# A change to a kernel

A Trainium2 kernel in raw Bass. Each change is traced through the code before it is run; then its result is given, and at the end why.

## The inputs

From the reference program:

~~~python
D_MODEL = 1024
BATCH = 1
SEQ = 512
DEPTH = 1
D_MIX = D_MODEL
D_HG = D_MIX // 2
HG_HEAD_DIM = 128
HG_HEADS = D_HG // HG_HEAD_DIM
D_RG = D_MIX - D_HG
RG_BLOCKS = 8
RG_BLOCK_DIM = D_RG // RG_BLOCKS
RG_CONV_W = 4
RG_CONV_LEFT = RG_CONV_W // 2
RG_C = 8.0
D_FF = 2816
CHUNK = 64
EPS = 1e-6
N_MOD = 9
IN_COLS = 5 * D_HG + 2 * D_RG
kernel_name = "hymba_hgrn2_rglru_macaron_adaln"
~~~

The reference program's inputs, by name, type and shape:

~~~text
x: float32 [1, 512, 1024]
c: float32 [1, 1024]
w_ada: float32 [1, 1024, 9216]
b_ada: float32 [1, 9216]
ffn1_norm: float32 [1, 1024]
ffn1_w1: float32 [1, 1024, 2816]
ffn1_w3: float32 [1, 1024, 2816]
ffn1_w2: float32 [1, 2816, 1024]
mix_norm: float32 [1, 1024]
w_in: float32 [1, 1024, 3584]
hg_lb_fwd: float32 [2, 512]
hg_lb_bwd: float32 [2, 512]
hg_out_norm: float32 [1, 128]
rg_conv_w: float32 [1, 4, 512]
rg_conv_b: float32 [1, 512]
rg_wa_fwd: float32 [1, 8, 64, 64]
rg_ba_fwd: float32 [1, 512]
rg_wx_fwd: float32 [1, 8, 64, 64]
rg_bx_fwd: float32 [1, 512]
rg_lam_fwd: float32 [1, 512]
rg_wa_bwd: float32 [1, 8, 64, 64]
rg_ba_bwd: float32 [1, 512]
rg_wx_bwd: float32 [1, 8, 64, 64]
rg_bx_bwd: float32 [1, 512]
rg_lam_bwd: float32 [1, 512]
w_out: float32 [1, 1024, 1024]
ffn2_norm: float32 [1, 1024]
ffn2_w1: float32 [1, 1024, 2816]
ffn2_w3: float32 [1, 1024, 2816]
ffn2_w2: float32 [1, 2816, 1024]
final_norm: float32 [1024]
~~~

## The kernel

This version passes the check below. Parts that the changes do not touch are left out, as marked.

~~~python
from contextlib import ExitStack
from itertools import islice
import numpy as np
import concourse.bass as bass
from concourse import mybir
F32 = mybir.dt.float32
F32R = mybir.dt.float32r
U8 = mybir.dt.uint8
ALU = mybir.AluOpType
ACT = mybir.ActivationFunctionType
P = 128
HALF = P // 2
T = 512
HT = T // 2
D = 1024
FF = 2816
KD = D // P
KF = FF // P
TC = T // P
HEADS = 4
RT = 4
N_MOD = 9
EPS = 1e-6
UNIT = KD * P
# ... lines 25 to 30 left out
PLAIN = 4
U_FFN1 = 0
U_DOWN1 = U_FFN1 + 2 * PLAIN
U_MIX = U_DOWN1 + KF
N_Z = 28
U_OUT = U_MIX + N_Z
# ... lines 37 to 40 left out
PAIRS = (KF - PLAIN) // 2
# ... lines 42 to 57 left out
DOWN_ROWS, MIX_ROWS = 40, 8
# ... lines 59 to 67 left out
def build(nc, xt, wu, ws, wada, c_rows, vecs_in, bd_in, consts_in, out):
    with ExitStack() as ctx:
        place = [nc.sbuf_base + (-nc.sbuf_base) % 64]
        def at(name, shape, dt, offset):
            n = int(np.prod(shape[1:])) * (1 if dt == U8 else 4)
            return nc.alloc_sbuf_tensor_at(name, shape, dt, offset=offset), offset + (n + 63) // 64 * 64
        def sb(name, shape, dt=F32):
            t, place[0] = at(name, shape, dt, place[0])
            return t
        def on_line(offset, phase):
            return offset + (phase - offset) % LINES
        def sem(name):
            return ctx.enter_context(nc.semaphore(name))
        x = sb("x", [P, KD, T])
        h_at = place[0]
        hhi = sb("hhi", [P, KD, T], F32R)
        hlo = sb("hlo", [P, KD, T], F32R)
# ... lines 85 to 92 left out
        whi, wlo = whiw[0][:, :, 0:UNIT], wlow[0][:, :, 0:UNIT]
        hi4, lo4 = (w[0][:, :, 0:UNIT].rearrange("p u (q n) -> p u q n", q=2) for w in (hi4w, lo4w))
        vecs = sb("vecs", [P, N_VEC])
        ident = sb("ident", [P, P])
        ones = sb("ones", [P, P])
        epst = sb("epst", [P, 1])
        cs32 = sb("cs32", [P, KD, COLUMNS])
        mods = sb("mods", [P, N_MOD * KD])
        scale = sb("scale", [P, 3 * KD])
        gates = sb("gates", [P, 3 * KD])
        rms = sb("rms", [P, TC])
        rinv = sb("rinv", [P, TC])
        tmp = sb("tmp", [P, 2, T])
        small = sb("small", [P, 136])
        sp4, nsp4 = small[:, 0:8], small[:, 8:16]
        lbm, omh = small[:, 16:24], small[:, 24:32]
# ... lines 109 to 114 stand in the diff
        raw2, off = at("raw2", [P, 2, UNIT], F32, off)
        rows, _ = at("rows", [P, 2, T], F32, off)
        sq, _ = at("sq", [P, 4, T], F32, arena + 2 * KF * T * 4)
        outt, _ = at("outt", [P, KD, T], F32, h_at)
        off = arena
        ghi2, _ = at("ghi2", [P, KF, T], F32R, off)
        forms, off = at("forms", [P, 4, 2, KD // 2 * HT], F32R, off + PLAIN * T * 4)
        xs, off = at("xs", [P, 2, T], F32, off)
        sraw_a0, off = at("sraw_a0", [P, 4, T], F32, off)
# ... lines 124 to 129 stand in the diff
        lox, off = at("lox", [P, 3, T], F32R, on_line(off, PHASE + 192))
        sraw_a = (sraw_a0, raw[:].rearrange("p u (q n) -> p (u q) n", q=2))
        sraw_b = (sraw_b0, sraw_b1)
        g2_at = on_line(off, PHASE)
        g2, off = at("g2", [P, KF, T], F32, g2_at)
        glo2, _ = at("glo2", [P, KF, T], F32R, g2_at)
        h32, t_at = at("h32", [P, KD, T], F32, g2_at + PLAIN * T * 4)
# ... lines 137 to 143 left out
        p1c, off = at("p1c", [P, 2, HT], F32, c_at)
        u2, off = at("u2", [P, HT], F32, off)
        u34, off = at("u34", [P, 2, HT], F32, off)
# ... lines 147 to 152 stand in the diff
        vn, off = at("vn", [P, TC, T], F32, off)
        pt, off = at("pt", [P, TC * TC, P], F32, off)
        w3, off = at("w3", [P, 2, 3, T], F32, off)
# ... lines 156 to 161 left out
        tot, off = at("tot", [P, 2, TC], F32, off)
        etot, off = at("etot", [P, 2, 2, TC], F32, off)
        lgend, off = at("lgend", [P, TC], F32, off)
        masks, _ = at("masks", [P, 5, 32], U8, off)
        fine, _ = at("fine", [P, TC, 32], F32, off + 192)
# ... lines 167 to 182 left out
        psum = ctx.enter_context(nc.psum_tensor("psum", [P, 8, T], F32))
        bank = [psum[:, b, :] for b in range(8)]
        def modq(q):
            return bank[6][:, 4 + 4 * q:8 + 4 * q]
# ... lines 187 to 195 stand in the diff
            return sq if n == 2 else sq2
        def half_sums(n, hf):
            return bank[6 + hf][:, 0:2]
        def half_rb(n, hf):
            return bank[6 + hf][:, 0:HT]
        def half_out(n, d, hf):
# ... lines 202 to 209 stand in the diff
            return X_AT[n] + d + 1 + 2 * hf
        def scaled(n, d):
            if n == 2 and d % 3 == 2:
                return csum[:, 0:T]
# ... lines 214 to 227 left out
        hi_done, lo_done, unit_used = sem("hi_done"), sem("lo_done"), sem("unit_used")
        ones_set, cs_done, small_done = sem("ones_set"), sem("cs_done"), sem("small_done")
        ada_added, mod_ready = sem("ada_added"), sem("mod_ready")
        cols_ready = sem("cols_ready")
        c_loaded, csr_loaded, csr_done = sem("c_loaded"), sem("csr_loaded"), sem("csr_done")
        sq_done, sq_added, sq_used = sem("sq_done"), sem("sq_added"), sem("sq_used")
        rms_done, rinv_done = sem("rms_done"), sem("rinv_done")
        rb_done, htmp_done = sem("rb_done"), sem("htmp_done")
        hhi_done, hlo_done = sem("hhi_done"), sem("hlo_done")
        zq_done, gelu_done = sem("zq_done"), sem("gelu_done")
        silu_done, gate_prod, ghi_done, glo_done = sem("silu_done"), sem("gate_prod"), sem("ghi_done"), sem("glo_done")
        half_done, x_part = sem("half_done"), sem("x_part")
# ... lines 240 to 244 left out
        g2hi_done, g2lo_done = sem("g2hi_done"), sem("g2lo_done")
        h32_done, t32_done, fhi_done, flo_done = sem("h32_done"), sem("t32_done"), sem("fhi_done"), sem("flo_done")
        x_ready, out_ready, stored = sem("x_ready"), sem("out_ready"), sem("stored")
# ... lines 248 to 253 stand in the diff
        rg_step, rg_scanned = sem("rg_step"), sem("rg_scanned")
        clamped, k_done, ln_done = sem("clamped"), sem("k_done"), sem("ln_done")
        cum_step, cum_ready, tot_ready, etot_done = sem("cum_step"), sem("cum_ready"), sem("tot_ready"), sem("etot_done")
# ... lines 257 to 265 left out
        def mod(name, i=0, n=1):
            m = MODS.index(name) * KD + i
            return mods[:, m:m + n]
        SHIFT = ("sh1", "sh2", "sh3")
        STEPS = 4 + len(LEVELS)
        COARSE = (3, 4)
        W = 32
# ... lines 273 to 321 left out
        def _(sp_):
# ... lines 323 to 339 left out
            def unit_pair(j):
                for s in range(2):
                    sp_.wait_ge(lo_done, 2 * j + (s - 1))
# ... lines 343 to 352 left out
            for n in range(2):
# ... lines 354 to 356 left out
                if n == 0:
                    sp_.wait_ge(lo_done, 5)
# ... lines 359 to 361 left out
                sp_.wait_ge(lo_done, u_down)
# ... lines 363 to 372 left out
                for d in range(KD):
                    sp_.wait_ge(out_ready, KD * hf + d + 1)
                    sp_.dma_start(out[d * P:(d + 1) * P, cols(hf)], outt[:, d, cols(hf)]).then_inc(stored, 16)
# ... lines 376 to 381 stand in the diff
                    pool.wait_ge(sq_done, SQUARES_AT[n] + 4)
                    nc.gpsimd.tensor_tensor(sq[:, 0:2, :], sq[:, 0:2, :], sq[:, 2:4, :], ALU.add).then_inc(sq_added, 1)
                    pool.wait_ge(sq_added, ADDED_AT[n] + 1)
                    nc.gpsimd.tensor_tensor(sq[:, 0, :], sq[:, 0, :], sq[:, 1, :], ALU.add).then_inc(sq_added, 1)
# ... lines 386 to 395 stand in the diff
                               ).then_inc(sum_loaded[s], 16)
            def long_sums(j, s):
                if not (opens(j) and s == 0):
                    pool.wait_ge(slo_done, 8 * j + (4 * s - 1))
                pool.wait_ge(sum_loaded[s], 16 * j + 16)
                nc.gpsimd.tensor_tensor(xs[:, 0, :], sraw_a[s][:, 2, :], sraw_a[s][:, 0, :], ALU.add).then_inc(xs_done, 1)
                pool.wait_ge(third_loaded[s], 16 * j + 16)
                pool.wait_ge(xs_done, 4 * j + (2 * s + 1))
                nc.gpsimd.tensor_tensor(xs[:, 1, :], xs[:, 0, :], sraw_b[s][:], ALU.add).then_inc(xs_done, 1)
# ... lines 405 to 417 stand in the diff
                    pool.wait_ge(ada_added, r - 3)
                pool.dma_start(ada[r % 4][:], wada[16 + r]).then_inc(ada_loaded[r % 4], 16)
            def down_rows(n):
                pool.wait_ge(slo_done, 4 * GROUPS * (n + 1))
                pool.dma_start(csr[:], c_rows).then_inc(csr_loaded, 16)
                first, behind = (0, DOWN_ROWS) if n == 0 else (DOWN_ROWS + MIX_ROWS, 8 * (N_MOD - 2))
                for r in range(first, behind):
# ... lines 425 to 427 left out
                    if r == 28:
                        add_squares(1, 0)
# ... lines 430 to 432 left out
            pool.wait_ge(unit_used, U_MIX)
            pool.wait_ge(sq_used, USED_AT[2])
# ... lines 435 to 443 left out
            for r in range(DOWN_ROWS, DOWN_ROWS + MIX_ROWS):
                load_row(r)
            for ct in range(RT):
# ... lines 447 to 454 stand in the diff
            add_squares(3, 1)
        @block.scalar
        def _(act):
            def hi(j, slot):
                act.wait_ge(raw_loaded[slot], 16 if isinstance(j, int) and j == 0 else 16 * j)
                if not (isinstance(j, int) and j == 0):
                    act.wait_ge(unit_used, 2 * j + (slot - 1))
                nc.scalar.activation(whi[:, slot, :], raw[:, slot, :], ACT.Copy).then_inc(hi_done, 1)
            def hi_u(u):
                if u < N_UNITS:
# ... lines 465 to 472 stand in the diff
            def root_half(n, hf):
                act.wait_ge(sq_used, USED_AT[n] + 3 + hf)
# ... lines 475 to 481 stand in the diff
                nc.scalar.activation(sq0[:, d, :], x[:, d, :], ACT.Square).then_inc(sq_done, 1)
            def hi_extra(slot):
                act.wait_ge(extra_loaded[slot], 16)
                nc.scalar.activation(whi2[:, slot, :], raw2[:, slot, :], ACT.Copy).then_inc(hi_done, 1)
            def h_copy(n, d):
                nc.scalar.activation(h32[:, d, :], scaled(n, d), ACT.Identity, bias=mod(SHIFT[n], d)).then_inc(h32_done, 1)
            def first_h(d):
                act.wait_ge(block_ready, 2 * (d // 2) + 1)
                act.wait_ge(htmp_done, d + 1)
                nc.scalar.activation(hhi[:, d, :], tmp[:, d % 2, :], ACT.Identity, bias=mod("sh1", d)).then_inc(hhi_done, 1)
            def rows_copy(q):
# ... lines 493 to 495 left out
                nc.scalar.activation(rows[:, q % 2, :], bank[4], ACT.Copy).then_inc(rows_copied, 1)
            def h_upper(n, d, hf=0):
                act.wait_ge(htmp_done, tile_at(n, d, hf))
                at_ = cols(hf) if n == 1 and d < 4 else slice(0, T)
                nc.scalar.activation(hhi[:, d, at_], scaled(n, d)[:, at_], ACT.Identity,
                                     bias=mod(SHIFT[n], d)).then_inc(hhi_done, 1)
            def turn(n, u):
# ... lines 503 to 512 left out
                if n == 1:
                    h_upper(n, 3, 0)
                    hi_u(u + 1)
                root_half(n, 1)
                if n == 1:
                    for d in range(KD):
                        h_upper(n, d, 1)
                        if d == 4:
                            hi_u(u + 2)
            def hi_second(slot):
                act.wait_ge(raw_loaded[slot], 32)
                act.wait_ge(unit_used, slot + 1)
                nc.scalar.activation(whi[:, slot, :], raw[:, slot, :], ACT.Copy).then_inc(hi_done, 1)
            def up_step(n, f, fp, i):
# ... lines 527 to 533 stand in the diff
                elif f:
                    hi_second(0)
                act.wait_ge(unit_used, 2 * j + 1)
                if n or f:
                    act.wait_ge(gate_prod, f + PLAIN * n)
                nc.scalar.activation(silu_of, bank[fp], ACT.Silu).then_inc(silu_done, 1)
                if is_last:
                    group_upper(PAIRS * n, 0, 0)
                    group_upper(PAIRS * n, 0, 1)
                elif not is_early:
                    hi(j + 1, 1)
                elif f:
                    hi_second(1)
                act.wait_ge(gate_prod, f + (PLAIN * n + 1))
                nc.scalar.activation(ghi2[:, f, :], g32_of, ACT.Copy).then_inc(ghi_done, 1)
            def group_upper(j, s, part):
                if opens(j) and s == 0:
                    if part < 2:
                        act.wait_ge(unit_used, DOWN_AT[j // PAIRS] - 1 + part)
                else:
                    act.wait_ge(prod_done, 14 * j + (7 * s - (5, 3, 1, 0)[part]))
                if part == 3:
                    act.wait_ge(third_loaded[s], 16 * j + 16)
                if part < 2:
                    act.wait_ge(sum_loaded[s], 16 * j + 16)
                    src, dst = sraw_a[s][:, 2 * part:2 * part + 2, :], hi4[:, part]
                elif part == 2:
                    act.wait_ge(xs_done, 4 * j + (2 * s + 2))
                    src, dst = xs[:], hix[:, 0:2, :]
                else:
                    src, dst = sraw_b[s][:], hix[:, 2, :]
                nc.scalar.activation(dst, src, ACT.Copy).then_inc(shi_done, 1)
            def first_copy(j, s):
# ... lines 567 to 569 left out
                nc.scalar.activation(p1c[:, s, :], sum_bank(0, s), ACT.Copy).then_inc(p1_copied, 1)
            def group_silu(j):
                act.wait_ge(prod_done, 14 * j + 7)
                if opens(j):
                    act.wait_ge(gate_prod, PLAIN * (j // PAIRS + 1))
                else:
                    act.wait_ge(g2_done, 2 * j)
                nc.scalar.activation(silu2[:, 0:HT], sum_bank(6, 0), ACT.Silu).then_inc(silu2_done, 1)
# ... lines 578 to 603 left out
            def ffn_up(n):
                j0 = PAIRS * n
# ... lines 606 to 683 left out
            def z_post(m):
# ... lines 685 to 692 left out
                src = z_bank(m)
# ... lines 694 to 700 left out
                else:
# ... lines 702 to 704 left out
                    slot = {"f": 0, "q": 1, "b": 2}[what]
                    nc.scalar.activation(w3[:, i % 2, slot, :], src, ACT.Tanh, scale=0.5).then_inc(z_evac, 1)
            def logs(h):
                if h:
                    act.wait_ge(cum_ready, 2 * h)
                for lane in range(2):
                    c = 4 * lane + h
                    act.wait_ge(clamped, 2 * h + lane + 1)
                    nc.scalar.activation(lg[:, 517 * lane:517 * lane + T], w3[:, h % 2, 2 * lane, :], ACT.Ln,
                                         bias=lbm[:, c:c + 1], scale=omh[:, c:c + 1]).then_inc(ln_done, 1)
                for lane in range(2):
# ... lines 716 to 718 left out
                    nc.scalar.activation(k, k, ACT.Identity, bias=omk[:, c:c + 1],
                                         scale=nomh[:, c:c + 1]).then_inc(k_done, 1)
            def gate_post(dr, ct):
# ... lines 722 to 725 left out
                nc.scalar.activation(ra[:, ct, :], bank[gate_bank(dr, ct)], ACT.Tanh, bias=half_b[:, gi:gi + 1],
                                     scale=0.5).then_inc(gate_evac, 1)
                nc.scalar.activation(ri[:, ct, :], bank[gate_bank(dr, ct) + 1], ACT.Tanh, bias=half_b[:, 8 + gi:9 + gi],
                                     scale=0.5).then_inc(gate_evac, 1)
                act.wait_ge(gate_evac, 2 * gi + 1)
                nc.scalar.activation(rt[:, ct, :], ra[:, ct, :], ACT.Tanh, bias=sp4[:, gi:gi + 1],
                                     scale=sp4[:, gi:gi + 1]).then_inc(tanh_done, 1)
# ... lines 733 to 739 left out
            def rg_exp(dr, ct):
                gi = RT * dr + ct
                act.wait_ge(tanh_done, gi + 1)
                nc.scalar.activation(ra[:, ct, :], ra[:, ct, :], ACT.Exp, bias=nsp4[:, gi:gi + 1],
                                     scale=nsp4[:, gi:gi + 1]).then_inc(a_done, 1)
# ... lines 745 to 771 left out
            def decay_far(h):
                act.wait_ge(qk_done, 10 * h + 2)
                act.wait_ge(etot_done, h + 1)
                for i, (e, lane, c, by) in enumerate(((0, 0, 3, 2), (1, 0, 0, 1), (1, 1, 0, 1), (0, 1, 3, 2))):
                    ins = nc.scalar.activation(far[:, i, :], qk[:, e, lane, c * P:(c + 1) * P], ACT.Copy,
                                               scale=etot[:, h % 2, lane, by:by + 1])
                ins.then_inc(far_done, 1)
            def block_copy(h, s):
# ... lines 780 to 782 left out
                src = score_bank(h, s)
# ... lines 784 to 787 left out
                else:
                    p4 = pt[:].rearrange("p (a b) t -> p a b t", a=TC)
                    dst = {1: p4[:, 0:2, 2:4, :], 2: p4[:, 2:4, 0:2, :], 3: pt[:, 0:16:5, :]}[s]
                    src = (src.rearrange("p (b t) -> p b t", b=4) if s == 3
# ... lines 792 to 802 left out
            def o_root(h):
                act.wait_ge(osum_done, h + 1)
                nc.scalar.activation(rms[:], sums(4), ACT.Sqrt, bias=epst[:],
                                     scale=1.0 / P).then_inc(orms_done, 1)
# ... lines 807 to 809 left out
            def y_upper(k):
# ... lines 811 to 815 left out
                src = hr[:, k, :] if k < RT else on[:, k - RT, :]
# ... lines 817 to 839 left out
            for r in range(HEADS):
# ... lines 841 to 849 left out
                for g, steps in enumerate(STEPS_AT[r == 3]):
# ... lines 851 to 891 left out
                    if r == 3:
                        if g and g % 2 == 0:
                            hi_u(U_OUT + g // 2 + 1)
                        if g == 1:
                            y_upper(2)
                            y_upper(3)
                        if g == 2:
                            y_upper(4)
# ... lines 900 to 918 stand in the diff
        def _(dve):
            def lo(j, slot):
                dve.wait_ge(hi_done, 2 * j + (slot + 1))
                nc.vector.tensor_tensor(wlo[:, slot, :], raw[:, slot, :], whi[:, slot, :],
                                        ALU.subtract).then_inc(lo_done, 1)
            def lo_u(u):
                if u < N_UNITS:
                    lo(u // 2, u % 2)
            def ada_row(r):
# ... lines 928 to 930 left out
                if k == 0 and r:
                    dve.wait_ge(mod_ready, r // 8)
                nc.vector.tensor_tensor_reduce(ada[r % 4][:], ada[r % 4][:], csr[:], 1.0, 0.0, ALU.mult, ALU.add,
                                               modt[:, k:k + 1]).then_inc(ada_added, 1)
                if k == 7:
                    j = r // 8 + 2
                    dve.wait_ge(ada_added, r + 1)
                    nc.vector.tensor_tensor(mods[:, 8 * j:8 * j + 8], modt[:],
                                            vecs[:, 8 * j + VEC["b_ada"]:8 * j + VEC["b_ada"] + 8], ALU.add).then_inc(mod_ready, 1)
            def add_first_squares(i):
                dve.wait_ge(sq_done, 4 * i + 4)
                a = 4 * i
                nc.vector.tensor_tensor(sq0[:, a:a + 2, :], sq0[:, a:a + 2, :], sq0[:, a + 2:a + 4, :], ALU.add
                                        ).then_inc(sq_added, 1)
                dve.wait_ge(sq_added, 2 * i + 1)
                nc.vector.tensor_tensor(sq0[:, a, :], sq0[:, a, :], sq0[:, a + 1, :], ALU.add).then_inc(sq_added, 1)
            def rows_add(q):
                dve.wait_ge(rows_done, 2 * q + 2)
                dve.wait_ge(rows_copied, q + 1)
                nc.vector.tensor_tensor(rows[:, q % 2, :], rows[:, q % 2, :], bank[5], ALU.add).then_inc(rows_added, 1)
# ... lines 951 to 957 left out
            def block_columns(q):
                if q == LAST:
                    dve.wait_ge(late_added, 4)
                    src = modt[:, 0:4]
                else:
                    dve.wait_ge(block_summed, q + 1)
                    src = modq(q)
# ... lines 965 to 979 left out
            def first_lower(d):
                dve.wait_ge(hhi_done, d + 1)
                nc.vector.scalar_tensor_tensor(hlo[:, d, :], tmp[:, d % 2, :], mod("sh1", d), hhi[:, d, :], ALU.add,
                                               ALU.subtract).then_inc(hlo_done, 1)
            def lower_extra(slot):
                dve.wait_ge(hi_done, 3 + slot)
                nc.vector.tensor_tensor(wlo2[:, slot, :], raw2[:, slot, :], whi2[:, slot, :], ALU.subtract
                                        ).then_inc(lo_done, 1)
# ... lines 988 to 993 left out
            def h_scaled(n, d, hf=0):
# ... lines 995 to 1000 left out
                elif n != 2 and d >= 2:
                    dve.wait_ge(hlo_done, tile_at(n, d - 2, 1 if d >= 4 else hf))
                by = scale[:, KD * n + d:KD * n + d + 1]
                if n == 2:
                    nc.vector.scalar_tensor_tensor(scaled(n, d), x[:, d, :], by, rb(n), ALU.mult, ALU.mult
                                                   ).then_inc(htmp_done, 1)
                elif d >= 4:
                    two = [t.rearrange("p (h t) -> p h t", h=2) for t in (tmp[:, d % 2, :], x[:, d, :])]
                    nc.vector.scalar_tensor_tensor(two[0], two[1], by, psum[:, 6:8, 0:HT], ALU.mult, ALU.mult
                                                   ).then_inc(htmp_done, 1)
# ... lines 1011 to 1016 stand in the diff
                nc.vector.scalar_tensor_tensor(hlo[:, d, at_], scaled(n, d)[:, at_], mod(SHIFT[n], d), hhi[:, d, at_], ALU.add,
                                               ALU.subtract).then_inc(hlo_done, 1)
            def first_turn(u):
# ... lines 1020 to 1025 left out
                lo_u(u)
# ... lines 1027 to 1034 left out
                lo_u(u + 1)
                for d in range(KD + 1):
                    if d == 6:
                        lo_u(u + 2)
                    if d < KD:
                        h_scaled(1, d, 1)
                    if d:
                        h_lower(1, d - 1, 1)
            def up_step(n, f, fp, i):
# ... lines 1044 to 1051 stand in the diff
                dve.wait_ge(silu_done, f + (PLAIN * n + 1))
                if after_first:
                    dve.wait_ge(glo_done, f + PLAIN * n)
                nc.vector.tensor_tensor(g32_of, silu_of, bank[2 + fp], ALU.mult).then_inc(gate_prod, 1)
                if is_last:
                    group_lower(PAIRS * n, 0, 1)
                elif after_first:
                    lo(j + 1, 1)
                dve.wait_ge(ghi_done, f + (PLAIN * n + 1))
                nc.vector.tensor_tensor(glo2[:, f, :], g32_of, ghi2[:, f, :], ALU.subtract).then_inc(glo_done, 1)
            def update(n, d, src):
                if n == 1:
                    dve.wait_ge(unit_used, U_OUT + max(OUT_BLOCKS.index((KD - 1, d)) // 8 + 1, 5 + (d > 1)))
                else:
                    dve.wait_ge(unit_used, DOWN_AT[n // 2] + HALF_UNITS
                                + (0 if d < 4 else PAIR_UNITS + d - 3))
                nc.vector.scalar_tensor_tensor(x[:, d, :], src, gates[:, KD * n + d:KD * n + d + 1], x[:, d, :],
                                               ALU.mult, ALU.add).then_inc(x_ready, 1)
            def update_part(n, d):
                dve.wait_ge(unit_used, DOWN_AT[n // 2] + HALF_UNITS + PAIR_UNITS)
                nc.vector.scalar_tensor_tensor(x[:, d, :], bank[d - 4], gates[:, KD * n + d:KD * n + d + 1], x[:, d, :],
                                               ALU.mult, ALU.add).then_inc(x_part, 1)
            def update_half(n, d, hf):
                if hf == 0:
                    dve.wait_ge(half_done, n + d - 5)
                else:
                    dve.wait_ge(unit_used, DOWN_AT[n // 2] + HALF_UNITS + PAIR_UNITS + d - 3)
                dve.wait_ge(x_part, n + d - 5)
                nc.vector.scalar_tensor_tensor(x[:, d, cols(hf)], half_out(n + 1, d, hf), gates[:, KD * n + d:KD * n + d + 1],
                                               x[:, d, cols(hf)], ALU.mult, ALU.add).then_inc(x_ready, 1)
            def gate_columns(n):
                dve.wait_ge(mod_ready, (1, 4, 7)[n])
                nc.vector.tensor_scalar(gates[:, KD * n:KD * n + KD], mod(("g1", "g2", "g3")[n], 0, KD), (0.5, 1.0, 0.5)[n], None,
                                        ALU.mult).then_inc(cols_ready, 1)
            def scale_columns(n):
                dve.wait_ge(mod_ready, (3, 6)[n - 1])
# ... lines 1088 to 1120 left out
            def group_lower(j, s, part):
# ... lines 1122 to 1124 left out
                if part < 2:
                    src, up, dst = sraw_a[s][:, 2 * part:2 * part + 2, :], hi4[:, part], lo4[:, part]
                elif part == 2:
                    src, up, dst = xs[:], hix[:, 0:2, :], lox[:, 0:2, :]
                else:
                    src, up, dst = sraw_b[s][:], hix[:, 2, :], lox[:, 2, :]
# ... lines 1131 to 1165 left out
            def token_sum(i, a, b):
                f, t = FORM_ORDER[i]
                dst = t32[:, t, :].rearrange("p (k t) -> p k t", t=HT)
# ... lines 1169 to 1203 left out
            def ffn_up(n):
                j0 = PAIRS * n
# ... lines 1206 to 1297 left out
            def convolve(ct):
                dve.wait_ge(z_evac, ct + 1)
                dve.wait_ge(rxp_zero, 2)
                for j in range(4):
                    tap = vec("conv_w", 4 * j + ct)
                    src = rxp[:, ct, j:j + T]
# ... lines 1304 to 1333 left out
            def z_post(m):
                what, i = Z_UNITS[m]
                lo_u(U_MIX + m + 2)
                if what in "qg":
                    dst = w3[:, i % 2, 1, :] if what == "q" else sg[:, i, :]
# ... lines 1339 to 1407 left out
            def mask_in_block(h, s):
# ... lines 1409 to 1411 left out
                src = score_bank(h, s)[:, 0:TC * W].rearrange("p (b t) -> p b t", b=TC)
# ... lines 1413 to 1435 left out
            def y_lower(k):
                dve.wait_ge(yhi_done, k + 1)
                src = hr[:, k, :] if k < RT else on[:, k - RT, :]
# ... lines 1439 to 1467 left out
            for r in range(HEADS):
# ... lines 1469 to 1543 left out
                else:
                    o_norm(2)
                    lo_u(U_OUT + 4)
            y_lower(6)
            rms_inverse(3, orms_done, orinv_done)
# ... lines 1549 to 1561 stand in the diff
                if d < KD:
# ... lines 1563 to 1568 stand in the diff
                if d == 0:
                    dve.wait_ge(rb_done, ROOTS_AT[3] + hf + 1)
                nc.vector.scalar_tensor_tensor(outt[:, d, cols(hf)], x[:, d, cols(hf)], vec("norm3", d), half_rb(3, hf),
# ... lines 1572 to 1585 left out
        def _(pe):
            def three(dst, slot, col, rhi, rlo, start, stop, up=whi, low=wlo):
                a, b = up[:, slot, col:col + P], low[:, slot, col:col + P]
                nc.tensor.matmul(dst, a, rhi, start=start, stop=False)
                nc.tensor.matmul(dst, a, rlo, start=False, stop=False)
# ... lines 1591 to 1606 stand in the diff
                for s in range(2):
                    pe.wait_ge(lo_done, 2 * j + (s + 1))
                    if not (isinstance(f, int) and f < 2) or n:
                        pe.wait_ge((silu_done, gate_prod)[s], f + (PLAIN * n - 1))
                    for k in range(KD):
                        ins = three(bank[2 * s + fp], s, k * P, hhi[:, k, :], hlo[:, k, :], k == 0, k == KD - 1)
                    ins.then_inc(unit_used, 1)
            def down_unit(n, half, slot, rhs, first, last, wait_for):
                wait_for()
                for t in range(2):
                    rhi, rlo = rhs(t)
                    for d in range(4):
                        ins = three(bank[(4, 0)[half] + d], slot, (4 * t + d) * P, rhi, rlo, first and t == 0,
                                    last and t == 1 and (half == 0 or d >= 2))
                ins.then_inc(unit_used, 1)
            def rhs_of(n, k):
                return lambda t: tuple(g[:, bass.ds(k + t, 1), :].rearrange("p a t -> p (a t)") for g in (ghi2, glo2))
            def product(j, s, i):
                first = opens(j)
                if i == 0:
                    if not first:
                        pe.wait_ge((silu2_done, g2_done)[s], 2 * j - 1)
                    elif s:
                        pe.wait_ge(gate_prod, PLAIN * (j // PAIRS + 1))
# ... lines 1631 to 1638 left out
                if i == 4 and first and s == 0:
                    pe.wait_ge(gate_prod, PLAIN * (j // PAIRS + 1))
# ... lines 1641 to 1644 left out
                dst = sum_bank(i, s)
# ... lines 1646 to 1663 left out
            def ffn_down(n):
                u0 = DOWN_AT[n]
                behind = PAIRS * (n + 1)
# ... lines 1667 to 1677 left out
                def wait_second():
                    pe.wait_ge(lo_done, u + 1)
                    pe.wait_ge(g2_done, 2 * behind)
                down_unit(n, 1, u % 2, rhs_of(n, 0), True, False, wait_second)
                with pe.Fori(0, (PAIR_UNITS - 3) // 2) as i:
                    for s in range(2):
                        v = u + 1 + s
                        def wait_in(v=v):
                            pe.wait_ge(lo_done, 2 * i + (v + 1))
                        down_unit(n, 1, v % 2, rhs_of(n, 4 * i + (2 + 2 * s)), False, False, wait_in)
                for s in range(2):
                    v = u0 + HALF_UNITS + PAIR_UNITS - 2 + s
                    def wait_pair(v=v):
                        pe.wait_ge(lo_done, v + 1)
# ... lines 1692 to 1695 left out
                def last_blocks(d, hf, ks):
                    v = unit_of(d)
                    if (d, hf) == (7, 1):
                        pe.wait_ge(x_ready, x_at(norm, 6))
# ... lines 1700 to 1703 left out
                for d in (4, 5):
                    pe.wait_ge(lo_done, unit_of(d) + 1)
                    for k in range(8):
                        rhi, rlo = rhs_of(n, KF - 8 + k)(0)
                        ins = three(bank[d - 4], unit_of(d) % 2, k * P, rhi, rlo, False, k == 7)
                    ins.then_inc(unit_used, 1)
                    if d == 4:
                        norm_sums(norm, 0)
                for d in (6, 7):
                    pe.wait_ge(lo_done, unit_of(d) + 1)
                    last_blocks(d, 0, range(8)).then_inc(half_done, 1)
                    if d == 7:
                        norm_sums(norm, 1)
                last_blocks(6, 1, range(4))
                half_sums_of(norm, 0)
                last_blocks(6, 1, range(4, 8)).then_inc(unit_used, 1)
# ... lines 1720 to 1739 stand in the diff
                for slot in (2, 3):
                    for c in (2 * hf, 2 * hf + 1):
                        ins = nc.tensor.matmul(half_sums(n, hf)[:, c % 2:c % 2 + 1], squares(n)[:, slot, c * P:(c + 1) * P], ones[:, 0:1],
                                               start=False, stop=(slot == 3), skip_group_check=True)
                ins.then_inc(sq_used, 1)
# ... lines 1745 to 1751 left out
            def keep_busy(b, n):
                for _ in range(n):
                    nc.tensor.matmul(bank[b][:, 0:P], ident[:], ones[:], start=True, stop=True)
# ... lines 1755 to 1759 left out
            def norm_rb(n):
                pe.wait_ge(rinv_done, ROOTS_AT[n] + 1)
                spread_roots(rb(n)).then_inc(rb_done, 1)
# ... lines 1763 to 1832 left out
            def z_half(m, part, hf=0):
# ... lines 1834 to 1837 left out
                if what == "v":
# ... lines 1839 to 1841 left out
                    for c in range(TC) if i >= 2 else (2 * hf, 2 * hf + 1):
                        dst, cc = bank[V_BANK[c]], slice(c * P, (c + 1) * P)
# ... lines 1844 to 1860 left out
            def gate_sums(dr, ct):
# ... lines 1862 to 1869 left out
                for w in range(2):
                    for a in (0, HALF):
                        b = a if w == 0 else HALF - a
                        src = (xc[:, ct, :], xsw[:, gi % 2, :])[w]
# ... lines 1874 to 1876 left out
            def scores(h, s):
# ... lines 1878 to 1884 left out
                dst = score_bank(h, s)
# ... lines 1886 to 1939 left out
            def out_blocks(first, behind):
                for n in range(first, behind):
                    k, o = OUT_BLOCKS[n]
                    u = U_OUT + n // 8
                    if n % 8 == 0:
                        pe.wait_ge(lo_done, u + 1)
                    if n == OUT_BLOCKS.index((0, 6)):
                        pe.wait_ge(on_done, HEADS)
                    if n == 0:
                        pe.wait_ge(z_evac, EVACS[-1])
                        pe.wait_ge(gate_evac, 16)
                    if n == OUT_BLOCKS.index((0, 4)):
                        evac_wait(pe, 3, STEPS - 1)
                    if o == 0:
                        pe.wait_ge(y_ready, k + 1)
                    ins = three(bank[o], u % 2, n % 8 * P, yhi[:, k, :], ylo[:, k, :], k == 0, k == KD - 1)
                    if n % 8 == 7:
                        ins.then_inc(unit_used, 1)
# ... lines 1958 to 1991 left out
            o_rb(2)
            pv(3)
            out_blocks(24, 26)
# ... lines 1995 to 2009 stand in the diff
            half_sums_of(3, 1)
            keep_busy(2, 4)
            half_rb_of(3, 1)
# ... lines 2013 to 2019 left out
def _quarters(w):
    b = w[:, PLAIN * P:].reshape(2, KD // 2, P, PAIRS, 2, P).transpose(3, 4, 0, 2, 1, 5).reshape(PAIRS, 2, 2, P, T)
# ... lines 2022 to 2081 left out
~~~

## The check

Each version is built for the chip and then run in the instruction-level simulator with its race detector on. The run must end, and the outputs must be finite and agree with the reference within bounds. A version can fail by a data race, a semaphore race, a deadlock, NaN or inf, wrong values, a read of memory that it has not written, or a refusal by the build. The simulator fills memory that was never written with NaN and refuses most reads of bytes that still belong to an earlier tile.

## Change 1, to the kernel above

~~~diff
--- before.py
+++ after.py
@@ -109,6 +109,9 @@
         nomh, omk = small[:, 120:128], small[:, 128:136]
         half_b, half_gain = small[:, 56:72], small[:, 72:73]
         modt = sb("modt", [P, KD])
+        sh_parts = sb("sh_parts", [P, KD, 2], F32R)
+        sh_pair = sb("sh_pair", [P, 2, 2])
+        sh_sum = sb("sh_sum", [P, 2])
         arena = on_line(place[0], PHASE)
         off = arena
         early, off = at("early", [P, BLOCKS, KD, T], F32, off)
@@ -124,6 +127,7 @@
         sraw_b0, off = at("sraw_b0", [P, T], F32, off)
         sraw_b1, off = at("sraw_b1", [P, T], F32, off)
         csr, _ = at("csr", [P, D], F32, off - 4 * D)
+        uhi, ulo = (at(f"u{part}", [P, KD, T], F32R, arena + (PLAIN + KD * p) * T * 4)[0] for p, part in enumerate(("hi", "lo")))
         ada = tuple(at(f"ada{i}", [P, D], F32, a)[0] for i, a in
                     enumerate((off - 12 * D, off - 8 * D, off, off + 4 * D)))
         hix, off = at("hix", [P, 3, T], F32R, on_line(off, PHASE + 64))
@@ -147,6 +151,8 @@
         csum, off = at("csum", [P, 2 * T], F32, off)
         silu2, off = at("silu2", [P, 2 * T], F32, off)
         silu_of, g32_of = silu2[:, 0:T], csum[:, 0:T]
+        third_of = p1c[:].rearrange("p u t -> p (u t)")
+        rb_sb = csum[:, T:2 * T]
         yhi, _ = at("yhi", [P, KD, T], F32R, h_at)
         ylo, _ = at("ylo", [P, KD, T], F32R, h_at + KD * T * 4)
         off = arena
@@ -187,9 +193,9 @@
         def of_block(t, q):
             return t[:, 0:2 * KD].rearrange("p (m d) -> p m d", m=2)[:, :, 2 * q:2 * q + 2]
         def sums(n):
-            return bank[(6, 7, 0, 7, 7)[n]][:, 0:TC]
+            return bank[(6, 7, 4, 7, 7)[n]][:, 0:TC]
         def rb(n):
-            return bank[(7, 7, 1, 7, 7)[n]]
+            return bank[(7, 7, 5, 7, 7)[n]]
         def cols(hf):
             return slice(hf * HT, hf * HT + HT)
         def squares(n):
@@ -202,8 +208,10 @@
             return bank[(4, 5, 3, 4)[2 * hf + d - 6]][:, 0:HT]
         V_BANK = (2, 5, 3, 4)
         SQUARES_AT = (0, 8, 18, 26)
-        ADDED_AT = (0, 4, 7, 11)
-        USED_AT = (0, 3, 7, 10)
+        ADDED_AT = (0, 4, 7, 13)
+        USED_AT = (0, 3, 7, 8)
+        SLOT2 = (0, 1, 2, 3, 2, 3, 1, 3)
+        FREED2 = (0, 0, 0, 0, 1, 1, 2, 3)
         ROOTS_AT = (0, 1, 3, 4)
         X_AT = (0, 0, 10, 18)
         def x_at(n, d, hf=0):
@@ -248,6 +256,10 @@
         masks_set = sem("masks_set")
         v_copied, z_evac, rxp_zero = sem("v_copied"), sem("z_evac"), sem("rxp_zero")
         conv_step, xc_ready = sem("conv_step"), sem("xc_ready")
+        uhi_done, ulo_done = sem("uhi_done"), sem("ulo_done")
+        sh_hi_done, sh_lo_done, sh_multiplied = sem("sh_hi_done"), sem("sh_lo_done"), sem("sh_multiplied")
+        sh_copied, sh_added, first_scaled = sem("sh_copied"), sem("sh_added"), sem("first_scaled")
+        rb_copied = sem("rb_copied")
         xsw_loaded = [sem(f"xsw_loaded{i}") for i in range(2)]
         gates_summed, gate_evac, tanh_done, a_done = sem("gates_summed"), sem("gate_evac"), sem("tanh_done"), sem("a_done")
         a2_done, one_a2, root_done = sem("a2_done"), sem("one_a2"), sem("root_done")
@@ -376,6 +388,13 @@
             sp_.wait_ge(stored, 16 * 2 * KD)
         @block.gpsimd
         def _(pool):
+            def add_third_squares():
+                for i, (dst, src, behind) in enumerate(((slice(0, 2), slice(2, 4), 4), (0, 1, 4), (2, 3, 6), (0, 2, 6),
+                                                        (0, 1, 7), (0, 3, 8))):
+                    pool.wait_ge(sq_done, SQUARES_AT[2] + behind)
+                    if i:
+                        pool.wait_ge(sq_added, ADDED_AT[2] + i)
+                    nc.gpsimd.tensor_tensor(sq[:, dst, :], sq[:, dst, :], sq[:, src, :], ALU.add).then_inc(sq_added, 1)
             def add_squares(n, part):
                 sq = squares(n)
                 if part == 0:
@@ -386,10 +405,6 @@
                 else:
                     pool.wait_ge(sq_done, SQUARES_AT[n] + 6)
                     nc.gpsimd.tensor_tensor(sq[:, 0, :], sq[:, 0, :], sq[:, 1, :], ALU.add).then_inc(sq_added, 1)
-                    if n == 2:
-                        pool.wait_ge(sq_done, SQUARES_AT[n] + 7)
-                        pool.wait_ge(sq_added, ADDED_AT[n] + 3)
-                        nc.gpsimd.tensor_tensor(sq[:, 0, :], sq[:, 0, :], sq[:, 2, :], ALU.add).then_inc(sq_added, 1)
             def add_fourth(j, s):
                 pool.wait_ge(base_loaded[s], 32 * j + 32)
                 pool.dma_start(sraw_a[s][:, 1:3, :], twice(quarter(j, s, 3)), accum_op=ALU.add
@@ -405,13 +420,13 @@
             def up_sums(n):
                 j0 = PAIRS * n
                 add_fourth(j0, 0)
+                long_sums(j0, 0)
                 add_fourth(j0, 1)
-                long_sums(j0, 0)
                 with pool.Fori(j0, j0 + PAIRS - 1) as j:
+                    long_sums(j, 1)
                     add_fourth(j + 1, 0)
-                    long_sums(j, 1)
+                    long_sums(j + 1, 0)
                     add_fourth(j + 1, 1)
-                    long_sums(j + 1, 0)
                 long_sums(j0 + PAIRS - 1, 1)
             def load_row(r):
                 if r % (DOWN_ROWS + MIX_ROWS) >= 4:
@@ -447,8 +462,7 @@
                 square_a(0, ct)
             for ct in range(RT):
                 square_a(1, ct)
-            add_squares(2, 0)
-            add_squares(2, 1)
+            add_third_squares()
             up_sums(1)
             down_rows(1)
             add_squares(3, 0)
@@ -465,8 +479,19 @@
                     hi(u // 2, u % 2)
             def square(n, d):
                 act.wait_ge(x_ready, x_at(n, d))
-                act.wait_ge(sq_used, USED_AT[n] + (d >= 4))
-                nc.scalar.activation(squares(n)[:, d % 4, :], x[:, d, :], ACT.Square).then_inc(sq_done, 1)
+                if n == 2 and d >= 4:
+                    act.wait_ge(sq_added, ADDED_AT[n] + FREED2[d])
+                else:
+                    act.wait_ge(sq_used, USED_AT[n] + (d >= 4))
+                slot = SLOT2[d] if n == 2 else d % 4
+                nc.scalar.activation(squares(n)[:, slot, :], x[:, d, :], ACT.Square).then_inc(sq_done, 1)
+            def u_upper(d):
+                act.wait_ge(x_ready, x_at(2, d))
+                nc.scalar.activation(uhi[:, d, :], x[:, d, :], ACT.Copy, scale=scale[:, 2 * KD + d:2 * KD + d + 1]
+                                     ).then_inc(uhi_done, 1)
+            def shift_upper():
+                act.wait_ge(mod_ready, 5)
+                nc.scalar.activation(sh_parts[:, :, 0], mod("sh3", 0, KD), ACT.Copy).then_inc(sh_hi_done, 1)
             def square_half(n, d, hf):
                 act.wait_ge(x_ready, x_at(n, d, hf))
                 nc.scalar.activation(squares(n)[:, d % 4, cols(hf)], x[:, d, cols(hf)], ACT.Square).then_inc(sq_done, 1)
@@ -475,7 +500,7 @@
                 nc.scalar.activation(rms[:, 2 * hf:2 * hf + 2], half_sums(n, hf), ACT.Sqrt, bias=epst[:],
                                      scale=1.0 / D).then_inc(rms_done, 1)
             def root(n):
-                act.wait_ge(sq_used, USED_AT[n] + 3)
+                act.wait_ge(sq_used, USED_AT[n] + (1 if n == 2 else 3))
                 nc.scalar.activation(rms[:], sums(n), ACT.Sqrt, bias=epst[:], scale=1.0 / D).then_inc(rms_done, 1)
             def first_square(d):
                 act.wait_ge(x_loaded[d // 2], 16)
@@ -527,7 +552,15 @@
                 j = (U_FFN1, U_FFN2)[n] // 2 + 2 * i + fp
                 is_early = n == 0 and f < 2
                 is_last = f == PLAIN - 1
-                if is_last:
+                if n and f == 0:
+                    act.wait_ge(first_scaled, 1)
+                    act.wait_ge(sh_added, 1)
+                    nc.scalar.activation(silu_of, silu_of, ACT.Silu, bias=sh_sum[:, 0:1]).then_inc(silu_done, 1)
+                    hi(j + 2, 0)
+                    act.wait_ge(gate_prod, PLAIN + 1)
+                    nc.scalar.activation(ghi2[:, f, :], g32_of, ACT.Copy).then_inc(ghi_done, 1)
+                    return
+                if is_last or n and f == 1:
                     pass
                 elif not is_early:
                     hi(j + 1, 0)
@@ -900,19 +933,25 @@
                             y_upper(5)
             o_copy(3)
             y_upper(6)
+            shift_upper()
             o_root(3)
             hi_u(U_OUT + 5)
             y_upper(7)
             for d in range(KD):
                 if d in (0, 2, 4):
                     hi_u(U_OUT + 6 + d // 2)
-                if d == KD - 1:
-                    hi_u(U_OUT + 9)
+                u_upper(d)
                 square(2, d)
+            hi_u(U_OUT + 9)
             root(2)
+            hi_u(U_OUT + 10)
             for d in range(KD):
                 h_upper(2, d)
                 h_copy(2, d)
+                if d == 0:
+                    nc.scalar.activation(rb_sb, rb(2), ACT.Copy).then_inc(rb_copied, 1)
+                if d == 4:
+                    hi_u(U_OUT + 11)
             ffn_up(1)
             ffn_down(1)
         @block.vector
@@ -1011,6 +1050,14 @@
                 else:
                     nc.vector.scalar_tensor_tensor(tmp[:, d % 2, cols(hf)], x[:, d, cols(hf)], by, half_rb(n, hf), ALU.mult,
                                                    ALU.mult).then_inc(htmp_done, 1)
+            def u_lower(d):
+                dve.wait_ge(uhi_done, d + 1)
+                nc.vector.scalar_tensor_tensor(ulo[:, d, :], x[:, d, :], scale[:, 2 * KD + d:2 * KD + d + 1], uhi[:, d, :], ALU.mult,
+                                               ALU.subtract).then_inc(ulo_done, 1)
+            def shift_lower():
+                dve.wait_ge(sh_hi_done, 1)
+                nc.vector.tensor_tensor(sh_parts[:, :, 1], mod("sh3", 0, KD), sh_parts[:, :, 0], ALU.subtract
+                                        ).then_inc(sh_lo_done, 1)
             def h_lower(n, d, hf=0):
                 dve.wait_ge(hhi_done, tile_at(n, d, hf))
                 at_ = cols(hf) if n == 1 and d < 4 else slice(0, T)
@@ -1044,8 +1091,27 @@
                 j = (U_FFN1, U_FFN2)[n] // 2 + 2 * i + fp
                 after_first = n or f
                 is_last = f == PLAIN - 1
+                if n and f == 0:
+                    dve.wait_ge(sh_multiplied, 2)
+                    nc.vector.tensor_copy(sh_pair[:], psum[:, 6:8, 0:2]).then_inc(sh_copied, 1)
+                    dve.wait_ge(rb_copied, 1)
+                    nc.vector.tensor_tensor(silu_of, rb_sb, bank[0], ALU.mult).then_inc(first_scaled, 1)
+                    dve.wait_ge(sh_copied, 1)
+                    nc.vector.tensor_tensor(sh_sum[:], sh_pair[:, :, 0], sh_pair[:, :, 1], ALU.add).then_inc(sh_added, 1)
+                    nc.vector.tensor_tensor(third_of, rb_sb, bank[2], ALU.mult).then_inc(first_scaled, 1)
+                    dve.wait_ge(first_scaled, 2)
+                    dve.wait_ge(sh_added, 1)
+                    dve.wait_ge(silu_done, PLAIN + 1)
+                    nc.vector.scalar_tensor_tensor(g32_of, third_of, sh_sum[:, 1:2], silu_of, ALU.add, ALU.mult
+                                                   ).then_inc(gate_prod, 1)
+                    lo(j + 2, 0)
+                    dve.wait_ge(ghi_done, PLAIN + 1)
+                    nc.vector.tensor_tensor(glo2[:, f, :], g32_of, ghi2[:, f, :], ALU.subtract).then_inc(glo_done, 1)
+                    return
                 if is_last:
                     group_lower(PAIRS * n, 0, 0)
+                elif n and f == 1:
+                    pass
                 elif after_first:
                     lo(j + 1, 0)
                 dve.wait_ge(unit_used, 2 * j + 2)
@@ -1549,13 +1615,19 @@
             o_norm(3)
             lo_u(U_OUT + 5)
             y_lower(7)
+            shift_lower()
             gate_columns(1)
             scale_columns(2)
             dve.wait_ge(cols_ready, 4)
             for d in range(KD):
                 if d in (0, 4, 7):
                     lo_u(U_OUT + (6 if d == 0 else 7 if d == 4 else 8))
+                if d == KD - 1:
+                    u_lower(d - 1)
                 update(1, d, bank[d])
+                if 0 < d < KD - 1:
+                    u_lower(d - 1)
+            u_lower(KD - 1)
             lo_u(U_OUT + 9)
             rms_inverse(2, rms_done, rinv_done, ROOTS_AT[2])
             for d in range(KD + 1):
@@ -1563,6 +1635,8 @@
                     h_scaled(2, d)
                 if d:
                     h_lower(2, d - 1)
+                if d in (2, 6):
+                    lo_u(U_OUT + 10 + d // 4)
             ffn_up(1)
             ffn_down(1)
             def final(d, hf):
@@ -1591,16 +1665,35 @@
                 return nc.tensor.matmul(dst, b, rhi, start=False, stop=stop)
             def up_step(n, f, fp, i):
                 j = (U_FFN1, U_FFN2)[n] // 2 + 2 * i + fp
-                if isinstance(f, int) and f == 0:
-                    for t in range(KD + 2):
-                        for s, k in ((0, t), (1, t - 2)):
+                if n and f == 0:
+                    for s in range(2):
+                        pe.wait_ge(lo_done, 2 * j + 1 + s)
+                        for k in range(KD):
+                            if s == 0:
+                                if k == KD - 1:
+                                    third_norm_sums()
+                                pe.wait_ge(ulo_done, k + 1)
+                            three(bank[2 * s], s, k * P, uhi[:, k, :], ulo[:, k, :], k == 0, k == KD - 1)
+                        pe.wait_ge(sh_lo_done, 1)
+                        for k in range(KD):
+                            nc.tensor.matmul(bank[6 + s][:, 0:2], whi[:, s, k * P:k * P + P], sh_parts[:, k, :], start=k == 0,
+                                             stop=False)
+                            ins = nc.tensor.matmul(bank[6 + s][:, 0:2], wlo[:, s, k * P:k * P + P], sh_parts[:, k, :], start=False,
+                                                   stop=k == KD - 1)
+                        ins.then_inc(unit_used, 1)
+                        if s == 0:
+                            norm_rb(2)
+                    return
+                if n and f == 1:
+                    for t in range(KD + 4):
+                        for s, k in ((0, t), (1, t - 4)):
                             if not 0 <= k < KD:
                                 continue
                             if k == 0:
                                 pe.wait_ge(lo_done, 2 * j + 1 + s)
                             if s == 0:
                                 pe.wait_ge(hlo_done, tile_at(2, k, 0))
-                            ins = three(bank[2 * s], s, k * P, hhi[:, k, :], hlo[:, k, :], k == 0, k == KD - 1)
+                            ins = three(bank[2 * s + 1], s, k * P, hhi[:, k, :], hlo[:, k, :], k == 0, k == KD - 1)
                             if k == KD - 1:
                                 ins.then_inc(unit_used, 1)
                     return
@@ -1720,20 +1813,21 @@
                 last_blocks(7, 1, range(2))
                 half_rb_of(norm, 0)
                 last_blocks(7, 1, range(2, 8)).then_inc(unit_used, 1)
+            def third_norm_sums():
+                pe.wait_ge(sq_added, ADDED_AT[2] + 6)
+                for c in range(TC):
+                    ins = nc.tensor.matmul(sums(2)[:, c:c + 1], sq[:, 0, c * P:(c + 1) * P], ones[:, 0:1], start=(c == 0),
+                                           stop=True, skip_group_check=True)
+                ins.then_inc(sq_used, 1)
             def norm_sums(n, part):
                 if part == 0:
                     pe.wait_ge(x_ready, x_at(n, 3))
-                    if n != 2:
-                        pe.wait_ge(x_part, n + 1)
-                if part < 2:
-                    pe.wait_ge(sq_added, ADDED_AT[n] + 2 + (2 if n == 2 else 1) * part)
-                else:
-                    pe.wait_ge(sq_done, SQUARES_AT[n] + 8)
+                    pe.wait_ge(x_part, n + 1)
+                pe.wait_ge(sq_added, ADDED_AT[n] + 2 + part)
                 for c in range(TC):
-                    dst = sums(2)[:, c:c + 1] if n == 2 else half_sums(n, c // 2)[:, c % 2:c % 2 + 1]
-                    ins = nc.tensor.matmul(dst, squares(n)[:, (0, 0, 3)[part], c * P:(c + 1) * P], ones[:, 0:1],
-                                           start=(part == 0 and c % (4 if n == 2 else 2) == 0), stop=(part == 2),
-                                           skip_group_check=True)
+                    dst = half_sums(n, c // 2)[:, c % 2:c % 2 + 1]
+                    ins = nc.tensor.matmul(dst, squares(n)[:, 0, c * P:(c + 1) * P], ones[:, 0:1],
+                                           start=(part == 0 and c % 2 == 0), stop=False, skip_group_check=True)
                 ins.then_inc(sq_used, 1)
             def half_sums_of(n, hf):
                 pe.wait_ge(sq_done, SQUARES_AT[n] + 8 + 2 * hf)
@@ -1995,15 +2089,7 @@
             o_sums(3)
             out_blocks(26, 28)
             o_rb(3)
-            out_blocks(28, 58)
-            norm_sums(2, 0)
-            out_blocks(58, 64)
-            norm_sums(2, 1)
-            keep_busy(2, 3)
-            norm_sums(2, 2)
-            keep_busy(2, 3)
-            norm_rb(2)
-            keep_busy(2, 11)
+            out_blocks(28, 64)
             ffn_up(1)
             ffn_down(1)
             keep_busy(2, 4)
~~~

### Trace

1. The hunks, in order.
- SBUF: new `sh_parts` [P,8,2] F32R, `sh_pair`, `sh_sum`. `uhi` and `ulo` are overlaid in the arena; `third_of` lies on `p1c`, `rb_sb` on `csum[:, T:2T]`.
- PSUM: `sums(2)` moves to bank 4, `rb(2)` to bank 5.
- Constants: `ADDED_AT`, `USED_AT`, `SLOT2`, `FREED2`.
- Semaphores: `uhi_done`, `ulo_done`, `sh_hi_done`, `sh_lo_done`, `sh_multiplied`, `sh_copied`, `sh_added`, `first_scaled`, `rb_copied`.
- Pool: `add_third_squares` with six adds; `up_sums` reordered.
- ACT: `square`, `u_upper`, `shift_upper`, `root`, an `up_step` branch for n=1 f=0, a new order of `hi_u`, the copy of rb.
- DVE: `u_lower`, `shift_lower`, an `up_step` branch, a new order of `lo_u`.
- PE: `up_step` branches for f=0 (banks 0, 2, 6, 7) and f=1 (banks 1, 3), `third_norm_sums`, `norm_sums` cut down, the tail of the mixer shortened.

2. Space. The three small tensors take 64 bytes each, padded, 192 in all. `uhi` starts at arena + 4*2048 = 8192 and ends at 24576; `ulo` ends at 40960. `forms` also starts at 8192 and takes 4*2*1024*4 = 32768 bytes, ending at 40960. The overlay therefore covers exactly `forms`. Which mixer buffers lie in those bytes is partly in left-out lines, and their last reads cannot be followed here.

3. Squares of norm 2. Do slots get rewritten too early? d=0..3 fill slots 0..3 and add 1 folds 2:4 into 0:2. d=4 and 5 go to slots 2 and 3 after `sq_added` 7+1 = 8. Add 2 folds 1 into 0; d=6 goes to slot 1 after 9. Add 3 folds 3 into 2 after `sq_done` 18+6; d=7 goes to slot 3 after 10. Adds 4, 5 and 6 take slots 2, 1 and 3 into 0, with waits of 6, 7 and 8 squares. The last gives `sq_added` 13, which is both `ADDED_AT[2] + 6` and the new `ADDED_AT[3]`. Each add waits for the previous one through `pool.wait_ge(sq_added, ADDED_AT[2] + i)`. Counts and slots agree.

4. `sq_used`. Norm 2 now gives one increment, 7 to 8. `root` waits for 7+1, and `USED_AT[3]` is 8. Consistent.

5. Banks before the new matmuls. `update(1, d, bank[d])` reads every bank. The first matmul into bank 0 comes after `pe.wait_ge(ulo_done, k + 1)`, and `u_lower(0)` needs `uhi_done` 1, which needs `x_ready` of tile 0. The read of bank 0 is thus over. Banks 4, 2, 6, 5 and 7 are written only after `third_norm_sums()` has seen `sq_added` 13, which implies all eight squares and all eight updates. No bank conflict follows.

6. Accumulation. `sums(2)` has start only at c=0; the PSUM page of the Trainium skill says that clears the bits of the bank, so columns 1 to 3 overwrite. Bank 6+s has start at k=0 only, then adds 15 more products over two columns. The sum of columns 0 and 1 is W·shift, as `sh_sum` needs.

7. Mod columns. `shift_upper` waits for `mod_ready` 5, between the 4 of g2 and the 6 of the third scale. Rows 0 to 39 give five increments in FFN 1's down part, so the wait ends. `u_upper` reads `scale`, written before `cols_ready` 4, before the updates that raise `x_ready`. Its `ACT.Copy` with a [P,1] scale has the form of `decay_far`.

8. Unit order around FFN 2. U_MIX = 30, U_OUT = 58, units 58 to 65 are out units and 66 is the first of FFN 2. ACT `hi_u(67)` waits for `unit_used` 66, all out units. `hi_u(68)` waits for 67, given by PE at the end of s=0, which needs only `ulo_done` 8, the third sums and `sh_lo_done`. `hi_u(69)`, at d=4, waits for 68, given after `norm_rb(2)` and s=1. `norm_rb(2)` needs `rinv_done`, which DVE gives after `lo_u(67)`. No cycle arises here.

9. Pool's new order. `long_sums(j,1)` needs `slo_done` 8j+3, the lowers of s=0. `long_sums(j+1,0)` needs 8j+7, the lowers of s=1, which follow `long_sums(j,1)`. `add_fourth(j+1,0)` stands between and waits on `base_loaded`, whose issue lines are left out. The printed waits run forwards.

10. The DVE branch for n=1, f=0. Its first line is `dve.wait_ge(sh_multiplied, 2)`. Who increments `sh_multiplied`? The natural place is the PE shift product, once for each s. There the last matmul into `bank[6 + s][:, 0:2]` is bound to `ins`, and the block ends with `ins.then_inc(unit_used, 1)`. The result of `three(...)` is not kept, and nothing else in that loop increments except `third_norm_sums` (`sq_used`) and `norm_rb` (`rb_done`).

11. Can another line supply it? The name is new in this diff, so a left-out unchanged line cannot hold it. In the added lines it stands twice: in its `sem("sh_multiplied")` declaration and in the DVE wait. Its value stays 0 and the wait asks for 2. By comparison the others have producers: `sh_copied` at `tensor_copy`, `sh_added` at the add, `first_scaled` at two multiplies, `rb_copied` at ACT, `sh_hi_done` and `sh_lo_done` in the shift helpers.

12. Does the run reach the wait? DVE calls `ffn_up(1)` after the norm 2 loop, and steps 3 to 9 show no earlier stop. The body of `ffn_up` is left out, but the PE and ACT branches are written for the same f=0 step. DVE stops there before `first_scaled` 1. ACT copies rb and then stops at `act.wait_ge(first_scaled, 1)`. PE completes f=0 and f=1, since those need only `lo_done` and `hlo_done`, then for f=2 waits for `silu_done` 2+4-1 = 5, which ACT never gives. SP then waits for `out_ready`.

13. Weighing. The missing increment is certain on every schedule: `sh_multiplied` has a waiter and no producer. The possible rival is a race of `uhi` and `ulo` with mixer buffers, some of whose offsets are not printed; nothing printed shows one. Operands appear legal, so a refusal by the build is unlikely. The forecast is a hang in the second FFN's first up step.

Verdict before the run: it deadlocks (chance of passing: 3 in 100).

### Result

The version failed with a data race.

~~~text
PsumBankConflict: PSUM bank conflict (core 0): Activation READ(psum) and the earlier DVE READ(psum) both use PSUM bank 5, partitions 0-31, and nothing orders them: the earlier instruction is DVE instruction #771 and engine Activation is only synchronized with DVE instructions through #770.
Prior Instruction I-3569 : DVE TensorScalarPtr out=[dt.float32@tmp_67_set+512:[[1024, 128], [1, 512]]] in=[dt.float32@x_49_set+512:[[4096, 128], [1, 512]], dt.float32@scale_63_set+17:[[24, 128], [1, 1]], dt.float32@psum_set+2560:[[4096, 128], [1, 512]]] op0=AluOpType.mult reverse0=False op1=AluOpType.mult reverse1=False apply_transpose=False is_tensor_scalar_addr=False is_scalar_tensor_tensor=True is_tensor_tensor_scan=False negate_second_output=False  update:S[htmp_done]++1
Current Instruction I-1805 : ACT Activation out=[dt.float32@csum_105_set+512:[[1024, 128], [1, 512]]] in=[dt.float32@psum_set+2560:[[4096, 128], [1, 512]], 0, 1, 0] func=ActivationFunctionType.Copy  update:S[rb_copied]++1
~~~

## Trying a fix

The message names two PSUM reads of bank 5. DVE #771 is `h_scaled(2, 1)`: x offset 512, scale column 17, output in the second half of `tmp`. The ACT read is `rb_sb <- rb(2)`, which the change put at `d == 0`. ACT has then waited only for the first `htmp_done`, so its order reaches #770, while DVE goes on reading `rb(2)` for later tiles. A repair must separate the copy from all eight reads; after `h_upper(2, KD - 1)` ACT has waited for the last one, and no new wait is needed. Behind this, steps 10 and 11 hold: `sh_multiplied` has no producer. The second shift product already raises `unit_used` to 2j + 2, so DVE can wait for that count.

~~~diff
--- before.py
+++ after.py
@@ -258,5 +258,5 @@
         conv_step, xc_ready = sem("conv_step"), sem("xc_ready")
         uhi_done, ulo_done = sem("uhi_done"), sem("ulo_done")
-        sh_hi_done, sh_lo_done, sh_multiplied = sem("sh_hi_done"), sem("sh_lo_done"), sem("sh_multiplied")
+        sh_hi_done, sh_lo_done = sem("sh_hi_done"), sem("sh_lo_done")
         sh_copied, sh_added, first_scaled = sem("sh_copied"), sem("sh_added"), sem("first_scaled")
         rb_copied = sem("rb_copied")
@@ -949,5 +949,5 @@
                 h_upper(2, d)
                 h_copy(2, d)
-                if d == 0:
+                if d == KD - 1:
                     nc.scalar.activation(rb_sb, rb(2), ACT.Copy).then_inc(rb_copied, 1)
                 if d == 4:
@@ -1093,5 +1093,5 @@
                 is_last = f == PLAIN - 1
                 if n and f == 0:
-                    dve.wait_ge(sh_multiplied, 2)
+                    dve.wait_ge(unit_used, 2 * j + 2)
                     nc.vector.tensor_copy(sh_pair[:], psum[:, 6:8, 0:2]).then_inc(sh_copied, 1)
                     dve.wait_ge(rb_copied, 1)
~~~

The copy now follows every DVE read of `rb(2)`, and DVE still waits for `rb_copied` before using `rb_sb`. PE reaches `unit_used` 68 without that copy, so no cycle is added, and the count covers banks 0, 2, 6 and 7. The remaining risk is a second hidden fault: `uhi` and `ulo` share bytes with `forms` and mixer buffers whose uses are left out. A pass is more likely than not. Chance of passing: 74 in 100.

The patched version passed the check.

The pass confirms the two edits together: bank 5 is read in order, and the f=0 step ends. Neither hunk was run alone, and the patched version was not run on a chip. The moved copy cures the race, and the `unit_used` wait cures the hang. The copy could instead precede `h_scaled(2, 0)`, with ACT waiting for `rb_done` and DVE for `rb_copied`; that order was not run.

## Why change 1 failed

By the Trainium skill's PSUM page, two engines on one bank and quadrant at once collide, reads against reads included, and ScalarE and VectorE reads were measured to raise `PSUM_COLLISION` with mostly wrong data. The collision on a chip was not run here. Before the change, ACT took `scaled(n, d)` from SBUF, and no printed ACT line read `rb(2)`. The second rule: a semaphore that is waited for needs a producer.

The trace in hindsight. Step 5 went wrong. It tested only the new PE writes against the reads of `update`, then wrote "No bank conflict follows". The added reader `nc.scalar.activation(rb_sb, rb(2), ACT.Copy)` was never set beside DVE's reads of the same bank. Step 12 mentions the copy only as done before ACT stops, and step 13 names only the `uhi`/`ulo` overlay as a possible rival race. Listing the readers of `rb(2)` and the value ACT has waited for at d=0 would have shown that tiles 1 to 7 were still open.

Steps 10 and 11 found a second fault that the code supports, and step 12 rightly says that DVE and then ACT would stop on it. Step 12 is wrong about PE. Its f=0 branch also waits for `ulo_done`, `sh_lo_done`, `sq_added` and `rinv_done`. At f=2 (j = 35) PE first meets `pe.wait_ge(lo_done, 2 * j + (s + 1))`, which asks for 71, and the `lo(j + 2, 0)` that would give it stands behind DVE's stuck wait, so PE would stop there before any wait for `silu_done`. Its sentence on SP is wrong too: `sp_.wait_ge(lo_done, u_down)` stands before the wait for `out_ready`, and `lo_done` stays at 70, short of the second FFN's down units, so SP would not get as far as `out_ready`. Step 8 says that the end of s=0 "needs only" three things and leaves out `lo_done` 67, which `lo_u(U_OUT + 8)` gives; its finding of no cycle stands. The hang was not run, because the checker stopped at the copy, and the patched version removed both faults at once. The slot, counter and byte counts of steps 2 to 4 and 8 recount correctly.

To carry over. When a change adds an access by one engine to a PSUM bank that another engine uses, check that waits order it before or after each of the other engine's accesses to the same quadrants, every pass of a loop included. Two reads need this as much as a read and a write.
